# RWKV time mixing and differential attention with norms over 256 tokens

A Trainium2 kernel in Tile, and a series of changes to it. Each change is traced through the code, then its result is given.

The kernel normalises 256 tokens of width 2048 and runs an RWKV block in four head groups `j`: `prep` forms decays and masked products, `inverse` solves the 64-token triangular systems, and `scan` carries the state over four chunks. `post`, `to_k` and the `w_out` GEMM add the result to `acc`, a differential attention block follows over the same four groups, and a last norm scales the output. Every large GEMM streams weights through `wtile`, which splits each tile into an F32R high part and a remainder, and `gemm_tok` or `gemm_ch` sums three matmuls per pair into PSUM. Pool `base` stays open for the whole kernel, `next_stage` replaces the stage pool (`start`, `rwkv`, `diff`), and the eight PSUM banks are three `gm` and five `in` slots. Data dependences and slot releases order the engines; no semaphore is written by hand.

## The inputs

The reference program's inputs, by name, type and shape:

~~~text
x: float32 [1, 256, 2048]
norm_w: float32 [2, 2048]
rwkv_mu: float32 [1, 6, 2048]
rwkv_w_in: float32 [1, 2048, 8192]
rwkv_w0: float32 [1, 2048]
rwkv_w1: float32 [1, 2048, 96]
rwkv_w2: float32 [1, 96, 2048]
rwkv_a0: float32 [1, 2048]
rwkv_a1: float32 [1, 2048, 96]
rwkv_a2: float32 [1, 96, 2048]
rwkv_k_k: float32 [1, 2048]
rwkv_k_a: float32 [1, 2048]
rwkv_r_k: float32 [1, 32, 64]
rwkv_ln_w: float32 [1, 2048]
rwkv_ln_b: float32 [1, 2048]
rwkv_w_out: float32 [1, 2048, 2048]
diff_w_in: float32 [1, 2048, 8192]
diff_lambda: float32 [1, 4, 64]
diff_subln_w: float32 [1, 128]
diff_w_out: float32 [1, 2048, 2048]
final_norm_w: float32 [2048]
~~~

## The kernel

This version passes the check below.

~~~python
import math
from contextlib import ExitStack
import concourse.bass as bass
import concourse.tile as tile
from concourse import mybir
from concourse.masks import make_identity
from concourse._compat import with_exitstack
F32 = mybir.dt.float32
F32R = mybir.dt.float32r
AF = mybir.ActivationFunctionType
ALU = mybir.AluOpType
AX = mybir.AxisListType
P = 128
D = 2048
T = 256
NT = T // P
KT = D // P
C = 64
NCH = T // C
NG = 4
NPG = 4
LORA = 96
DECAY_HALF = 0.5 * math.exp(-0.5)
NORM_EPS = 1e-6
GN_EPS = 64e-5
SUBLN_EPS = 1e-5
LAMBDA_INIT = 0.8 - 0.6 * math.exp(-0.3 * 1)
N_DIFF_HEADS = 16
MASKED = 1e30
@with_exitstack
def rwkv_diff_trunk(ctx, tc, x, norm_w, mu, w_in, w0, w1, w2, a0, a1, a2, k_k, k_a, r_k, ln_w, ln_b,
                    w_out, d_w_in, d_lam, d_subw, d_w_out, fin_w, out):
    nc = tc.nc
    base = ctx.enter_context(tc.tile_pool(name="base", bufs=1))
    stage = ExitStack()
    pools = {"cur": stage.enter_context(tc.tile_pool(name="start", bufs=1))}
    psp = ctx.enter_context(tc.tile_pool(name="psp", bufs=1, space=bass.MemoryType.PSUM))
    dr = ctx.enter_context(tc.tile_pool(name="dr", bufs=1, space=bass.MemoryType.DRAM))
    uid = [0]
    def S(shape, tag, bufs=1, dt=F32):
        uid[0] += 1
        return base.tile(shape, dt, name=f"{tag}_{uid[0]}", tag=tag, bufs=bufs)
    def L(shape, tag, bufs=1, dt=F32):
        uid[0] += 1
        return pools["cur"].tile(shape, dt, name=f"{tag}_{uid[0]}", tag=tag, bufs=bufs)
    def next_stage(name):
        stage.close()
        pools["cur"] = stage.enter_context(tc.tile_pool(name=name, bufs=1))
    def G():
        uid[0] += 1
        return psp.tile([P, 512], F32, name=f"gm_{uid[0]}", tag="gm", bufs=3)
    def I():
        uid[0] += 1
        return psp.tile([P, 512], F32, name=f"in_{uid[0]}", tag="in", bufs=5)
    V, A, PE, DMA = nc.vector, nc.scalar, nc.tensor, nc.sync
    mm = PE.matmul
    xin = L([P, NT, D], "xin")
    xr = x[0].rearrange("(t p) d -> p t d", p=P)
    for t in range(NT):
        for q in range(2):
            DMA.dma_start(xin[:, t, q * 1024:(q + 1) * 1024], xr[:, t, q * 1024:(q + 1) * 1024])
    prm = L([P, P], "prm")
    DMA.dma_start(prm[0:32, :], norm_w.rearrange("l (k p) -> (l k) p", p=P))
    DMA.dma_start(prm[32:128, :], mu[0].rearrange("s (k p) -> (s k) p", p=P))
    prm2 = L([65, P], "prm2")
    DMA.dma_start(prm2[0:16, :], k_k[0].rearrange("(k p) -> k p", p=P))
    DMA.dma_start(prm2[16:32, :], k_a[0].rearrange("(k p) -> k p", p=P))
    DMA.dma_start(prm2[32:48, :], r_k[0].rearrange("(k h) n -> k (h n)", h=2))
    DMA.dma_start(prm2[48:64, :], a0[0].rearrange("(k p) -> k p", p=P))
    DMA.dma_start(prm2[64:65, :], d_subw)
    w1s = L([P, KT, LORA], "w1s")
    a1s = L([P, KT, LORA], "a1s")
    DMA.dma_start(w1s, w1[0].rearrange("(k p) e -> p k e", p=P))
    DMA.dma_start(a1s, a1[0].rearrange("(k p) e -> p k e", p=P))
    ident = S([P, P], "ident")
    make_identity(nc, ident)
    zeros = S([P, C], "zeros")
    nc.gpsimd.memset(zeros, 0.0)
    eps = S([P, 3], "eps")
    nc.gpsimd.memset(eps[:, 0:1], NORM_EPS)
    nc.gpsimd.memset(eps[:, 1:2], GN_EPS)
    nc.gpsimd.memset(eps[:, 2:3], SUBLN_EPS)
    ind = S([P, 2], "ind")
    nc.gpsimd.memset(ind, 0.0)
    nc.gpsimd.memset(ind[0:64, 0:1], 1.0)
    nc.gpsimd.memset(ind[64:128, 1:2], 1.0)
    mask = S([P, 2, C], "mask")
    nc.gpsimd.memset(mask, 1.0)
    for h in range(2):
        for i, op in ((0, ALU.is_gt), (1, ALU.is_ge)):
            m = mask[64 * h:64 * h + 64, i, :]
            nc.gpsimd.affine_select(out=m, in_=m, pattern=[[1, C]], compare_op=op, fill=0.0, base=0,
                                    channel_multiplier=-1)
    mtri = S([P, 2, 65], "mtri")
    nc.gpsimd.memset(mtri, 0.0)
    for h in range(2):
        m = mtri[64 * h:64 * h + 64, h, :]
        nc.gpsimd.memset(m, 1.0)
        nc.gpsimd.affine_select(out=m, in_=m, pattern=[[1, 65]], compare_op=ALU.is_ge, fill=0.0, base=-1,
                                channel_multiplier=-1)
        m = mtri[64 * h:64 * h + 32, h, :]
        V.tensor_scalar(m, m, -1.0, None, op0=ALU.add)
    zid = S([P, 16, 32], "zid")
    zid1 = L([P, 16, 32], "zid1")
    nc.gpsimd.memset(zid, 1.0)
    nc.gpsimd.memset(zid1, 1.0)
    nc.gpsimd.affine_select(out=zid, in_=zid, pattern=[[-2, 16], [1, 32]], compare_op=ALU.is_equal, fill=0.0,
                            base=0, channel_multiplier=0)
    nc.gpsimd.affine_select(out=zid1, in_=zid1, pattern=[[-2, 16], [1, 32]], compare_op=ALU.is_equal, fill=0.0,
                            base=-1, channel_multiplier=0)
    dup = L([P, 4], "dup")
    nc.gpsimd.memset(dup, 1.0)
    nc.gpsimd.affine_select(out=dup, in_=dup, pattern=[[-32, 4]], compare_op=ALU.is_ge, fill=0.0, base=-16,
                            channel_multiplier=1)
    nc.gpsimd.affine_select(out=dup, in_=dup, pattern=[[32, 4]], compare_op=ALU.is_ge, fill=0.0, base=31,
                            channel_multiplier=-1)
    odd = L([P, 1], "odd")
    V.tensor_reduce(odd, dup, axis=AX.X, op=ALU.add)
    V.tensor_tensor(zid1, zid1, zid, op=ALU.subtract)
    V.scalar_tensor_tensor(zid, zid1, odd, zid, op0=ALU.mult, op1=ALU.add)
    pps = I()
    PE.transpose(out=pps[:, 0:128], in_=prm, identity=ident)
    PE.transpose(out=pps[:, 128:193], in_=prm2, identity=ident[0:65, 0:65])
    par = S([P, 193], "par")
    V.tensor_copy(par, pps[:, 0:193])
    omu = S([P, 96], "omu")
    V.tensor_scalar(omu, par[:, 32:128], -1.0, 1.0, op0=ALU.mult, op1=ALU.add)
    der = S([P, 16 * 5 + 1], "der")
    kkc = par[:, 128:144]
    rkc = par[:, 160:176]
    nkk, hkk, hka, oka, ha0 = (der[:, 16 * i:16 * i + 16] for i in range(5))
    subw = der[:, 80:81]
    V.tensor_scalar(nkk, kkc, -1.0, None, op0=ALU.mult)
    V.tensor_scalar(hkk, kkc, 0.5, None, op0=ALU.mult)
    V.tensor_scalar(hka, par[:, 144:160], 0.5, None, op0=ALU.mult)
    V.tensor_scalar(oka, par[:, 144:160], -0.5, 1.0, op0=ALU.mult, op1=ALU.add)
    V.tensor_scalar(ha0, par[:, 176:192], 0.5, None, op0=ALU.mult)
    V.tensor_scalar(subw, par[:, 192:193], 0.5 * (1.0 - LAMBDA_INIT), None, op0=ALU.mult)
    def rms_scale(ss, n, tag):
        r = S([P, ss.shape[1]], tag)
        A.activation(r, ss, AF.Sqrt, bias=eps[:, 0:1], scale=1.0 / n)
        V.reciprocal(r, r)
        return r
    def wtile(w, k0, c0):
        with tc.high_priority(offset=100000):
            raw = S([P, 2, 512], "wraw", 3)
            DMA.dma_start(raw, w[k0 * P:(k0 + 2) * P, c0:c0 + 512].rearrange("(k p) c -> p k c", p=P))
            hi = S([P, 2, 512], "whi", 3, F32R)
            A.copy(hi, raw)
            lo = S([P, 2, 512], "wlo", 3, F32R)
            V.tensor_tensor(lo, raw, hi.bitcast(F32), op=ALU.subtract)
        return hi, lo
    def gemm_tok(xs, w, k0, c0):
        ps = [G(), G()]
        n = len(xs)
        for kp in range(0, n, 2):
            hi, lo = wtile(w, k0 + kp, c0)
            for i in range(2):
                xk = xs[kp + i]
                for t in range(NT):
                    sl = slice(t * P, (t + 1) * P)
                    first, last = kp + i == 0, kp + i == n - 1
                    mm(ps[t], xk[:, 0, sl], hi[:, i, :], start=first, stop=False)
                    mm(ps[t], xk[:, 0, sl], lo[:, i, :], start=False, stop=False)
                    mm(ps[t], xk[:, 1, sl], hi[:, i, :], start=False, stop=last)
        return ps
    def gemm_ch(xs, w, k0, c0):
        ps = [G(), G()]
        n = len(xs)
        for kp in range(0, n, 2):
            hi, lo = wtile(w, k0 + kp, c0)
            for i in range(2):
                xk = xs[kp + i]
                for b in range(4):
                    o = ps[b // 2][:, (b % 2) * T:(b % 2 + 1) * T]
                    sl = slice(b * P, (b + 1) * P)
                    first = kp + i == 0 and b % 2 == 0
                    last = kp + i == n - 1 and b % 2 == 1
                    mm(o, hi[:, i, sl], xk[:, 0, :], start=first, stop=False)
                    mm(o, hi[:, i, sl], xk[:, 1, :], start=False, stop=False)
                    mm(o, lo[:, i, sl], xk[:, 0, :], start=False, stop=last)
        return ps
    ss0 = S([P, NT], "ss0")
    ht = S([P, KT, T + 1], "big")
    V.memset(ht[:, :, 0:1], 0.0)
    for t in range(NT):
        sq = L([P, D], "sq")
        A.activation(sq, xin[:, t, :], AF.Square, accum_out=ss0[:, t:t + 1])
    rs0 = rms_scale(ss0, D, "rs0")
    for t in range(NT):
        V.tensor_scalar(xin[:, t, :], xin[:, t, :], rs0[:, t:t + 1], None, op0=ALU.mult)
    for kp in range(0, KT, 2):
        ps = I()
        for i in range(2):
            for t in range(NT):
                PE.transpose(out=ps[:, i * T + t * P:i * T + (t + 1) * P],
                             in_=xin[:, t, (kp + i) * P:(kp + i + 1) * P], identity=ident)
        for i in range(2):
            if i == 0:
                A.activation(ht[:, kp + i, 1:T + 1], ps[:, i * T:(i + 1) * T], AF.Copy,
                             scale=par[:, kp + i:kp + i + 1])
            else:
                V.tensor_scalar(ht[:, kp + i, 1:T + 1], ps[:, i * T:(i + 1) * T], par[:, kp + i:kp + i + 1], None,
                                op0=ALU.mult)
    def mix(path, k):
        col = path * 16 + k
        m1 = S([P, T], "mx1", 2)
        A.activation(m1, ht[:, k, 1:T + 1], AF.Copy, scale=omu[:, col:col + 1])
        xs = S([P, T], "mx2", 2)
        V.scalar_tensor_tensor(xs, ht[:, k, 0:T], par[:, 32 + col:33 + col], m1, op0=ALU.mult, op1=ALU.add)
        return xs
    def split(src, scale, scale_ap=None, xk=None):
        if xk is None:
            xk = S([P, 2, T], "xs", 18, F32R)
        s = scale if scale_ap is None else scale_ap
        A.activation(xk[:, 0, :], src, AF.Copy, scale=s)
        V.scalar_tensor_tensor(xk[:, 1, :], src, s, xk[:, 0, :].bitcast(F32), op0=ALU.mult, op1=ALU.subtract)
        return xk
    def mix_split(path):
        tiles = []
        for k in range(KT):
            xs = mix(path, k)
            xk = S([P, 2, T], "xs", 18, F32R)
            A.copy(xk[:, 0, :], xs)
            V.tensor_tensor(xk[:, 1, :], xs, xk[:, 0, :].bitcast(F32), op=ALU.subtract)
            tiles.append(xk)
        return tiles
    tw = S([LORA + 1, T], "tw")
    ta = S([LORA, T], "ta")
    nc.gpsimd.memset(tw[LORA:LORA + 1, :], 1.0)
    for path, wl, dst in ((1, w1s, tw), (4, a1s, ta)):
        ps = I()
        for k in range(KT):
            xs = mix(path, k)
            mm(ps[0:LORA, 0:T], wl[:, k, :], xs, start=(k == 0), stop=(k == KT - 1))
        if path == 1:
            A.activation(dst[0:LORA, :], ps[0:LORA, 0:T], AF.Tanh)
        else:
            V.tensor_copy(dst, ps[0:LORA, 0:T])
    next_stage("rwkv")
    bdt = [L([P, NCH, P], f"bdt{i}") for i in range(1)]
    kdt = [L([P, NCH, P], f"kdt{i}") for i in range(1)]
    vd = [L([P, NPG, P], f"vd{i}") for i in range(2)]
    ud = L([P, NPG, P], "ud")
    sd = L([P, NPG, P], "sd")
    zf = L([P, NPG * NCH, C], "zf")
    for t_ in bdt + kdt + vd + [ud, sd, zf]:
        nc.gpsimd.memset(t_, 0.0)
    rd = dr.tile([KT, P, T], F32, name="rd")
    vdr = dr.tile([T, D], F32, name="vdr")
    xs_r = mix_split(0)
    for j in range(NG):
        ps = gemm_ch(xs_r, w_in[0], 0, 512 * j)
        for i in range(2):
            ev = L([P, 512], "y", 8)
            A.copy(ev, ps[i])
            DMA.dma_start(rd[4 * j + 2 * i:4 * j + 2 * i + 2].rearrange("b p t -> p b t"),
                          ev.rearrange("p (b t) -> p b t", b=2))
    xs_v = mix_split(3)
    for j in range(NG):
        ps = gemm_tok(xs_v, w_in[0], 0, 2 * D + 512 * j)
        for t in range(NT):
            ev = L([P, 512], "y", 8)
            A.copy(ev, ps[t])
            DMA.dma_start(vdr[t * P:(t + 1) * P, 512 * j:512 * j + 512], ev)
    xs_k = mix_split(2)
    kt_ = S([P, KT, T], "acc")
    ys = {}
    bon = {}
    def chunks(ap):
        return ap.rearrange("p (c t) -> p c t", c=NCH)
    def prep(j):
        w2s = L([LORA + 1, 512], "w2s")
        DMA.dma_start(w2s[0:LORA, :], w2[0, :, 512 * j:512 * j + 512])
        DMA.dma_start(w2s[LORA:LORA + 1, :], w0[0:1, 512 * j:512 * j + 512])
        a2s = L([LORA, 512], "a2s")
        DMA.dma_start(a2s, a2[0, :, 512 * j:512 * j + 512])
        th = L([P, NT, 512], "th")
        for t in range(NT):
            ps = I()
            mm(ps, tw[:, t * P:(t + 1) * P], w2s, start=True, stop=True)
            A.activation(th[:, t, :], ps, AF.Tanh, scale=0.5)
        V.tensor_scalar(th, th, 1.0, None, op0=ALU.add)
        nb = I()
        nbv = nb[:, 0:32].rearrange("p (e t q h) -> p e t q h", e=2, t=NT, q=NPG)
        for q in range(NPG):
            b = 4 * j + q
            sq = L([P, T], "sq", 2)
            A.activation(sq, kt_[:, b, :], AF.Square, scale=kkc[:, b:b + 1])
            for t in range(NT):
                mm(nbv[:, 0, t, q, :], sq[:, t * P:(t + 1) * P], ind, start=True, stop=True)
        rn = L([P, NT, NPG, 2], "rn", 2)
        V.tensor_scalar(rn, nbv[:, 0], 1e-24, None, op0=ALU.max)
        V.reciprocal(rn, rn)
        rns = L([P, NPG, NCH], "rns", 2)
        for h in range(2):
            for e in range(2):
                V.tensor_copy(rns[64 * h:64 * h + 64].rearrange("p q (t e) -> p q t e", e=2)[:, :, :, e],
                              rn[64 * e:64 * e + 64, :, :, h].rearrange("p t q -> p q t"))
        dcy = L([P, NPG, NCH - 1], "dcy", 2)
        ws = L([P, NPG, NCH, C], "ws")
        art, gks, gbr, bks = [], [], [], []
        bps = I()
        bpv = bps[:, 0:16].rearrange("p (t q h) -> p t q h", t=NT, q=NPG)
        for q in range(NPG):
            b = 4 * j + q
            kb = kt_[:, b, :]
            rt = L([P, T], "rt", 1)
            DMA.dma_start(rt, rd[b])
            zps = I()
            mm(zps[:, 0:T], a2s[:, q * P:(q + 1) * P], ta, start=True, stop=True)
            ti = L([P, T], "ti", 1)
            A.activation(ti, zps[:, 0:T], AF.Tanh, bias=ha0[:, b:b + 1], scale=0.5)
            lps = I()
            for t in range(NT):
                mm(lps[:, 130 * t:130 * t + 130], th[:, t, q * P:(q + 1) * P], mtri.rearrange("p h j -> p (h j)"),
                   start=True, stop=True)
            pp = L([P, NCH, 65], "pp", 1)
            pi = L([P, NCH, 65], "pi", 1)
            A.activation(pp.rearrange("p c j -> p (c j)"), lps[:, 0:260], AF.Exp, scale=-DECAY_HALF)
            A.activation(pi.rearrange("p c j -> p (c j)"), lps[:, 0:260], AF.Exp, scale=DECAY_HALF)
            V.tensor_tensor(dcy[:, q, :], pp[:, 0:3, 64], pi[:, 1:4, 0], op=ALU.mult)
            e2 = L([P, T], "e2", 1)
            V.scalar_tensor_tensor(chunks(e2), chunks(ti), 1.0, pi[:, :, 1:65], op0=ALU.add, op1=ALU.mult)
            kf = L([P, T], "kf", 1)
            A.activation(kf, ti, AF.Identity, bias=oka[:, b:b + 1], scale=hka[:, b:b + 1])
            V.tensor_tensor(kf, kf, kb, op=ALU.mult)
            ar = L([P, NCH, 2, C], "art", 4)
            V.scalar_tensor_tensor(ar[:, :, 0, :], chunks(kb), nkk[:, b:b + 1], pp[:, :, 0:64], op0=ALU.mult,
                                   op1=ALU.mult)
            V.tensor_tensor(ar[:, :, 1, :], chunks(rt), pp[:, :, 1:65], op=ALU.mult)
            bd, kd = bdt[0], kdt[0]
            for h in range(2):
                s = slice(64 * h, 64 * h + 64)
                V.scalar_tensor_tensor(bd[s, :, s], chunks(kb)[s], hkk[s, b:b + 1], chunks(e2)[s], op0=ALU.mult,
                                       op1=ALU.mult)
                V.tensor_tensor(kd[s, :, s], chunks(kf)[s], pi[s, :, 1:65], op=ALU.mult)
            pr = L([P, T], "sq", 2)
            V.scalar_tensor_tensor(pr, rt, rkc[:, b:b + 1], kf, op0=ALU.mult, op1=ALU.mult)
            for t in range(NT):
                mm(bpv[:, t, q, :], pr[:, t * P:(t + 1) * P], ind, start=True, stop=True)
            gb = I()
            gk = I()
            for src, ps in ((bd, gb), (kd, gk)):
                for c in range(NCH):
                    mm(ps[:, c * P:(c + 1) * P], src[:, c, :], ar[:, c, :, :].rearrange("p a t -> p (a t)"),
                       start=True, stop=True)
            gkm = L([P, NCH, 2, C], "gkm", 4)
            V.tensor_tensor(gkm.rearrange("p c a t -> p c (a t)"), gk.rearrange("p (c t) -> p c t", c=NCH),
                            mask.rearrange("p a t -> p (a t)").unsqueeze(1).broadcast_to([P, NCH, P]), op=ALU.mult)
            gbm = L([P, NCH, C], "gbm", 4)
            gbv = gb.rearrange("p (c a t) -> p c a t", c=NCH, a=2)
            V.tensor_tensor(gbm, gbv[:, :, 1, :], mask[:, 1, :].unsqueeze(1).broadcast_to([P, NCH, C]), op=ALU.mult)
            V.tensor_tensor(ws[:, q], gbv[:, :, 0, :], rns[:, q, :].unsqueeze(2).broadcast_to([P, NCH, C]),
                            op=ALU.mult)
            bk = L([P, NCH, 2, C], "bks", 4)
            for e, src in ((0, bd), (1, kd)):
                tp = I()
                tpv = tp.rearrange("p (c n) -> p c n", c=NCH)
                for c in range(NCH):
                    PE.transpose(out=tpv[:, c, :], in_=src[:, c, :], identity=ident)
                A.copy(bk[0:64, :, e, :], tpv[0:64, :, 0:64])
                V.tensor_copy(bk[64:128, :, e, :], tpv[64:128, :, 64:128])
            art.append(ar)
            gks.append(gkm)
            gbr.append(gbm)
            bks.append(bk)
        bo = L([P, NT, NPG, 2], "bon", 3)
        V.tensor_copy(bo, bpv)
        bon[j] = bo
        return dict(art=art, gk=gks, gb=gbr, bk=bks, ws=ws, rns=rns, dcy=dcy)
    def inverse(j, g):
        ws = g["ws"].rearrange("p q c t -> p (q c) t")
        wp = L([P, 32, 32], "wp")
        for q in range(4):
            s = slice(32 * q, 32 * q + 32)
            o = 32 * (q % 2)
            V.transpose(out=wp[s], in_=ws[s, :, o:o + 32].rearrange("p c t -> p t c").unsqueeze(2)
                        .broadcast_to([32, 32, 2, 16]))
        zp = L([P, 16, 32], "zp")
        V.tensor_copy(zp, zid)
        for t in range(31, 0, -1):
            c0 = t // 2
            n = 16 - c0
            tmp = L([P, 136], "itmp", 1)
            tv = tmp[:, 0:n * t].rearrange("p (n i) -> p n i", n=n)
            V.tensor_tensor(tv, wp[:, t, 0:t].unsqueeze(1).broadcast_to([P, n, t]),
                            zp[:, c0:16, t:t + 1].broadcast_to([P, n, t]), op=ALU.mult)
            V.tensor_tensor(zp[:, c0:16, 0:t], zp[:, c0:16, 0:t], tv, op=ALU.add)
        for q in range(4):
            s = slice(32 * q, 32 * q + 32)
            o = 32 * (q % 2)
            V.transpose(out=zf[s, :, o:o + 32].rearrange("p c (k d) -> p k d c", d=2), in_=zp[s])
        zt = L([P, 16, 32], "zp")
        for q in (0, 2):
            s = slice(32 * q, 32 * q + 32)
            V.transpose(out=zt[s], in_=zf[s, :, 0:32])
        m1p = I()
        m1 = L([P, 16, 32], "wp")
        for pc in range(16):
            for h in range(2):
                s, d = slice(64 * h, 64 * h + 32), slice(64 * h + 32, 64 * h + 64)
                mm(m1p[d, pc * 32:pc * 32 + 32], ws[s, pc, 32:64], zt[s, pc, :], start=True, stop=True)
        A.copy(m1[32:64], m1p[32:64].rearrange("p (c t) -> p c t", c=16))
        V.tensor_copy(m1[96:128], m1p[96:128].rearrange("p (c t) -> p c t", c=16))
        zps = I()
        for pc in range(16):
            for h in range(2):
                s, d = slice(64 * h, 64 * h + 32), slice(64 * h + 32, 64 * h + 64)
                mm(zps[s, pc * 32:pc * 32 + 32], m1[d, pc, :], zf[d, pc, 32:64], start=True, stop=True)
        A.copy(zf[0:32, :, 32:64], zps[0:32].rearrange("p (c t) -> p c t", c=16))
        V.tensor_copy(zf[64:96, :, 32:64], zps[64:96].rearrange("p (c t) -> p c t", c=16))
    def scan(j, g):
        y = [L([P, 512], "y", 8) for _ in range(NT)]
        prev = None
        for c in range(NCH):
            vt, ut = vd[c % 2], ud
            vsrc = vdr[c * C:(c + 1) * C, 512 * j:512 * j + 512].rearrange("s (q h n) -> s q h n", q=NPG, h=2)
            for h in range(2):
                s = slice(64 * h, 64 * h + 64)
                DMA.dma_start(vt[s, :, s], vsrc[:, :, h, :])
            xy = I()
            xyv = xy.rearrange("p (q n) -> p q n", q=NPG)
            for q in range(NPG):
                mm(xyv[:, q, :], g["gk"][q][:, c].rearrange("p a t -> p (a t)"), vt[:, q, :], start=(q == 0),
                   stop=False)
            if c > 0:
                for q in range(NPG):
                    mm(xyv[:, q, :], g["art"][q][:, c].rearrange("p a t -> p (a t)"), sd[:, q, :], start=False,
                       stop=False)
            mm(xy[0:64, 0:2], zeros, zeros[:, 0:2], start=False, stop=True)
            xs = L([P, NPG, C], "xsc", 2)
            A.copy(xs[0:64], xyv[0:64, :, 0:64])
            V.tensor_copy(xs[64:128], xyv[0:64, :, 64:128])
            us = I()
            usv = us[:, 0:256].rearrange("p (q n) -> p q n", q=NPG)
            for q in range(NPG):
                for h in range(2):
                    s = slice(64 * h, 64 * h + 64)
                    mm(usv[s, q, :], zf[s, q * NCH + c, :], xs[s, q, :], start=True, stop=True)
            for h in range(2):
                s = slice(64 * h, 64 * h + 64)
                V.tensor_tensor(ut[s, :, s], usv[s], g["rns"][s, :, c:c + 1].broadcast_to([64, NPG, C]), op=ALU.mult)
            for q in range(NPG):
                mm(xyv[64:128, q, :], g["gb"][q][:, c, :], ut[:, q, :], start=False, stop=(q == NPG - 1))
            if c < NCH - 1:
                ds_ = I()
                dsv = ds_[:, 0:256].rearrange("p (q n) -> p q n", q=NPG)
                for e, op in ((1, vt), (0, ut)):
                    for q in range(NPG):
                        for h in range(2):
                            s = slice(64 * h, 64 * h + 64)
                            mm(dsv[s, q, :], g["bk"][q][s, c, e, :], op[s, q, s], start=(e == 1 and q == 0),
                               stop=(e == 0 and q == NPG - 1))
                st = L([P, NPG, C], "st", 2)
                dbc = g["dcy"][:, :, c:c + 1].broadcast_to([P, NPG, C])
                if prev is None:
                    V.tensor_tensor(st, dsv, dbc, op=ALU.mult)
                else:
                    V.tensor_tensor(st, dsv, prev, op=ALU.add)
                    V.tensor_tensor(st, st, dbc, op=ALU.mult)
                A.copy(sd[0:64, :, 0:64], st[0:64])
                V.tensor_copy(sd[64:128, :, 64:128], st[64:128])
                prev = st
            p0 = 64 * (c % 2)
            A.copy(y[c // 2][p0:p0 + 64, :], xy[64:128, :])
        ys[j] = y
    for j in range(NG):
        ps = gemm_ch(xs_k, w_in[0], 0, D + 512 * j)
        for i in range(2):
            A.copy(kt_[:, 4 * j + 2 * i:4 * j + 2 * i + 2, :].rearrange("p b t -> p (b t)"), ps[i])
        g = prep(j)
        inverse(j, g)
        scan(j, g)
    xs_g = mix_split(5)
    pw = S([P, 8, 512], "big")
    def bc_heads(ap, n=8):
        return ap.unsqueeze(2).broadcast_to([P, n, 512 // n])
    def post(j, gps):
        lnw, lnb, sq = pw[:, 0], pw[:, 1], pw[:, 2]
        DMA.dma_start(lnw, ln_w[0:1, 512 * j:512 * j + 512].broadcast_to([P, 512]))
        DMA.dma_start(lnb, ln_b[0:1, 512 * j:512 * j + 512].broadcast_to([P, 512]))
        outs = []
        for t in range(NT):
            gt = pw[:, 3 + t]
            A.activation(gt, gps[t], AF.Tanh, scale=0.5)
            V.scalar_tensor_tensor(gt, gt, 1.0, gps[t], op0=ALU.add, op1=ALU.mult)
            y = ys[j][t]
            yv = y.rearrange("p (h n) -> p h n", h=8)
            mn = L([P, 8], "mn", 2)
            V.tensor_reduce(mn, yv, axis=AX.X, op=ALU.add)
            V.tensor_scalar(mn, mn, -1.0 / 64, None, op0=ALU.mult)
            V.tensor_tensor(yv, yv, bc_heads(mn), op=ALU.add)
            A.activation(sq, y, AF.Square)
            vr = L([P, 8], "vr", 2)
            V.tensor_reduce(vr, sq.rearrange("p (h n) -> p h n", h=8), axis=AX.X, op=ALU.add)
            A.activation(vr, vr, AF.Sqrt, bias=eps[:, 1:2], scale=1.0 / 64)
            V.reciprocal(vr, vr)
            V.tensor_tensor(yv, yv, bc_heads(vr), op=ALU.mult)
            V.tensor_tensor(y, y, lnw, op=ALU.mult)
            vn = pw[:, 5 + t]
            DMA.dma_start(vn, vdr[t * P:(t + 1) * P, 512 * j:512 * j + 512])
            vnv = vn.rearrange("p (h n) -> p h n", h=8)
            V.tensor_tensor(vnv, vnv, bc_heads(bon[j][:, t].rearrange("p q h -> p (q h)")), op=ALU.mult)
            V.tensor_tensor(vn, vn, lnb, op=ALU.add)
            V.tensor_tensor(y, y, vn, op=ALU.add)
            V.tensor_tensor(y, y, gt, op=ALU.mult)
            outs.append(y)
        return outs
    def to_k(outs):
        tiles = []
        for kp in range(2):
            ps = I()
            for i in range(2):
                for t in range(NT):
                    PE.transpose(out=ps[:, i * T + t * P:i * T + (t + 1) * P],
                                 in_=outs[t][:, (2 * kp + i) * P:(2 * kp + i + 1) * P], identity=ident)
            for i in range(2):
                tiles.append(split(ps[:, i * T:(i + 1) * T], 0.5))
        return tiles
    for j in range(NG):
        gps = gemm_tok(xs_g, w_in[0], 0, 3 * D + 512 * j)
        ys[j] = post(j, gps)
    acc = S([P, NT, D], "acc")
    for t in range(NT):
        DMA.dma_start(acc[:, t, :], xr[:, t, :])
    ss1 = S([P, NT, 4], "ss1")
    xt = []
    for half in range(2):
        for cb in range(4):
            if cb == 0:
                yt = to_k(ys[2 * half]) + to_k(ys[2 * half + 1])
                if half == 1:
                    next_stage("diff")
            ps = gemm_tok(yt, w_out[0], 8 * half, 512 * cb)
            for t in range(NT):
                a = acc[:, t, 512 * cb:512 * cb + 512]
                V.tensor_tensor(a, ps[t], a, op=ALU.add)
                if half == 1:
                    sq = L([P, 512], "psq", 1)
                    A.activation(sq, a, AF.Square, accum_out=ss1[:, t, cb:cb + 1])
            if half == 1:
                for kp in range(2):
                    tp = I()
                    for i in range(2):
                        k = 4 * cb + 2 * kp + i
                        for t in range(NT):
                            PE.transpose(out=tp[:, i * T + t * P:i * T + (t + 1) * P],
                                         in_=acc[:, t, k * P:(k + 1) * P], identity=ident)
                    for i in range(2):
                        k = 4 * cb + 2 * kp + i
                        xt.append(split(tp[:, i * T:(i + 1) * T], None, par[:, 16 + k:17 + k],
                                        None if k < 8 else L([P, 2, T], "xt", 8, F32R)))
    def row_scale(ss, tag):
        tot = L([P, NT], tag + "t")
        V.tensor_reduce(tot, ss, axis=AX.X, op=ALU.add)
        return rms_scale(tot, D, tag)
    rs1 = row_scale(ss1, "rs1")
    rsh = L([P, NT], "rsh")
    V.tensor_scalar(rsh, rs1, 0.5, None, op0=ALU.mult)
    ones = L([P, P], "ones")
    nc.gpsimd.memset(ones, 1.0)
    rbp = I()
    for t in range(NT):
        dg = L([P, P], "dg", 2)
        V.tensor_scalar(dg, ident, rs1[:, t:t + 1], None, op0=ALU.mult)
        mm(rbp[:, t * P:(t + 1) * P], ones, dg, start=True, stop=True)
    rb = L([P, 2, T], "rb")
    V.tensor_scalar(rb[:, 0, :], rbp[:, 0:T], 0.125, None, op0=ALU.mult)
    V.tensor_copy(rb[:, 1, :], rbp[:, 0:T])
    dl = L([P, 4, 64], "dl")
    DMA.dma_start(dl.rearrange("p a b -> p (a b)"),
                  d_lam[0].rearrange("a b -> (a b)").unsqueeze(0).broadcast_to([P, 256]))
    lv = L([P, 2, 64], "lv")
    dlv = dl.rearrange("p (e a) b -> p e a b", a=2)
    V.tensor_tensor(lv, dlv[:, :, 0, :], dlv[:, :, 1, :], op=ALU.mult)
    ls = L([P, 2], "ls")
    V.tensor_reduce(ls, lv, axis=AX.X, op=ALU.add)
    A.activation(ls, ls, AF.Exp)
    nlam = L([P, 1], "nlam")
    V.tensor_tensor(nlam, ls[:, 1:2], ls[:, 0:1], op=ALU.subtract)
    V.tensor_scalar(nlam, nlam, -LAMBDA_INIT, None, op0=ALU.add)
    dist = L([P, 384], "dist")
    disti = L([P, 384], "disti", 1, mybir.dt.int32)
    nc.gpsimd.iota(disti[:, 0:128], pattern=[[-1, 128]], base=0, channel_multiplier=1)
    nc.gpsimd.iota(disti[:, 128:384], pattern=[[-1, 256]], base=128, channel_multiplier=1)
    nc.gpsimd.tensor_copy(dist, disti)
    nc.gpsimd.affine_select(out=dist[:, 0:128], in_=dist[:, 0:128], pattern=[[-1, 128]], compare_op=ALU.is_ge,
                            fill=MASKED, base=0, channel_multiplier=1)
    nc.gpsimd.affine_select(out=dist[:, 128:384], in_=dist[:, 128:384], pattern=[[-1, 256]], compare_op=ALU.is_ge,
                            fill=MASKED, base=128, channel_multiplier=1)
    segs = ((0, 128), (128, 384))
    yt2 = []
    yth = [S([P, 8, 2, T], "big", 1, F32R), L([P, 8, 2, T], "yt2", 1, F32R)]
    for j in range(NG):
        qk = []
        for e in range(2):
            ps = gemm_ch(xt, d_w_in[0], 0, e * D + 512 * j)
            dst = L([P, 4, T], ("qt", "kt2")[e], 2)
            for i in range(2):
                V.tensor_tensor(dst[:, 2 * i:2 * i + 2, :], ps[i].rearrange("p (b t) -> p b t", b=2),
                                rb[:, e, :].unsqueeze(1).broadcast_to([P, 2, T]), op=ALU.mult)
            qk.append(dst)
        qt, kt2 = qk
        ps = gemm_tok(xt, d_w_in[0], 0, 2 * D + 512 * j)
        vv = []
        for t in range(NT):
            v_ = L([P, 512], "vv", 4)
            A.activation(v_, ps[t], AF.Copy, scale=rs1[:, t:t + 1])
            vv.append(v_)
        ps = gemm_tok(xt, d_w_in[0], 0, 3 * D + 512 * j)
        gg = []
        for t in range(NT):
            g_ = L([P, 512], "gt", 2)
            A.activation(g_, ps[t], AF.Tanh, scale=rsh[:, t:t + 1])
            V.scalar_tensor_tensor(g_, g_, 1.0, ps[t], op0=ALU.add, op1=ALU.mult)
            gg.append(g_)
        po = [I(), I()]
        ssq = L([P, NT, 4], "ssq", 2)
        i0 = L([P, NT, 4], "i0", 2)
        osq = L([P, P], "osq")
        for h in range(4):
            slope = 2.0 ** (-8.0 * (4 * j + h + 1) / N_DIFF_HEADS)
            sc = L([P, 2, 384], "sc", 2)
            for m in range(2):
                s = slice(64 * m, 64 * m + 64)
                sp = I()
                mm(sp[:, 0:128], qt[s, h, 0:128], kt2[s, h, 0:128], start=True, stop=True)
                mm(sp[:, 128:384], qt[s, h, 128:256], kt2[s, h, :], start=True, stop=True)
                V.scalar_tensor_tensor(sc[:, m, :], dist, -slope, sp[:, 0:384], op0=ALU.mult, op1=ALU.add)
            mx = L([P, NT, 2], "mxx", 2)
            for t, (b0, b1) in enumerate(segs):
                V.tensor_reduce(mx[:, t, :], sc[:, :, b0:b1], axis=AX.X, op=ALU.max)
            V.tensor_scalar(mx, mx, -1.0, None, op0=ALU.mult)
            sm = L([P, NT, 2], "sm", 2)
            for t, (b0, b1) in enumerate(segs):
                for m in range(2):
                    A.activation(sc[:, m, b0:b1], sc[:, m, b0:b1], AF.Exp, bias=mx[:, t, m:m + 1],
                                 accum_out=sm[:, t, m:m + 1])
            ri = L([P, NT, 2], "ri", 2)
            V.reciprocal(ri, sm)
            V.tensor_copy(i0[:, :, h], ri[:, :, 0])
            cf = L([P, NT], "cf", 2)
            V.scalar_tensor_tensor(cf, sm[:, :, 0], nlam, ri[:, :, 1], op0=ALU.mult, op1=ALU.mult)
            at = L([P, 384], "at", 2)
            for t, (b0, b1) in enumerate(segs):
                V.scalar_tensor_tensor(at[:, b0:b1], sc[:, 1, b0:b1], cf[:, t:t + 1], sc[:, 0, b0:b1], op0=ALU.mult,
                                       op1=ALU.add)
            tp = I()
            for i in range(3):
                PE.transpose(out=tp[:, i * P:(i + 1) * P], in_=at[:, i * P:(i + 1) * P], identity=ident)
            att = L([P, 384], "att", 2)
            A.copy(att, tp[:, 0:384])
            hs = slice(h * P, (h + 1) * P)
            mm(po[0][:, hs], att[:, 0:128], vv[0][:, hs], start=True, stop=True)
            mm(po[1][:, hs], att[:, 128:256], vv[0][:, hs], start=True, stop=False)
            mm(po[1][:, hs], att[:, 256:384], vv[1][:, hs], start=False, stop=True)
            for t in range(NT):
                A.activation(osq, po[t][:, hs], AF.Square, scale=i0[:, t, h:h + 1], accum_out=ssq[:, t, h:h + 1])
        A.activation(ssq, ssq, AF.Sqrt, bias=eps[:, 2:3], scale=1.0 / 128)
        V.reciprocal(ssq, ssq)
        V.tensor_tensor(ssq, ssq, i0, op=ALU.mult)
        V.tensor_tensor(ssq, ssq, rs1.unsqueeze(2).broadcast_to([P, NT, 4]), op=ALU.mult)
        yo = []
        for t in range(NT):
            y = L([P, 512], "y", 4)
            for h in range(4):
                hs = slice(h * P, (h + 1) * P)
                V.scalar_tensor_tensor(y[:, hs], po[t][:, hs], ssq[:, t, h:h + 1], gg[t][:, hs], op0=ALU.mult,
                                       op1=ALU.mult)
            yo.append(y)
        for kp in range(2):
            ps = I()
            for i in range(2):
                for t in range(NT):
                    PE.transpose(out=ps[:, i * T + t * P:i * T + (t + 1) * P],
                                 in_=yo[t][:, (2 * kp + i) * P:(2 * kp + i + 1) * P], identity=ident)
            for i in range(2):
                yk = yth[j // 2][:, 4 * (j % 2) + 2 * kp + i]
                src = ps[:, i * T:(i + 1) * T]
                A.activation(yk[:, 0, :], src, AF.Copy, scale=subw)
                V.scalar_tensor_tensor(yk[:, 1, :], src, subw, yk[:, 0, :].bitcast(F32), op0=ALU.mult,
                                       op1=ALU.subtract)
                yt2.append(yk)
    ss2 = L([P, NT, 4], "ss2")
    for half in range(2):
        for cb in range(4):
            ps = gemm_tok(yt2[8 * half:8 * half + 8], d_w_out[0], 8 * half, 512 * cb)
            for t in range(NT):
                a = acc[:, t, 512 * cb:512 * cb + 512]
                V.tensor_tensor(a, ps[t], a, op=ALU.add)
                if half == 1:
                    sq = L([P, 512], "psq", 1)
                    A.activation(sq, a, AF.Square, accum_out=ss2[:, t, cb:cb + 1])
    rs2 = row_scale(ss2, "rs2")
    orr = out[0].rearrange("(t p) d -> p t d", p=P)
    for q in range(4):
        sl = slice(512 * q, 512 * q + 512)
        fw = L([P, 512], "gt", 2)
        DMA.dma_start(fw, fin_w[sl].unsqueeze(0).broadcast_to([P, 512]))
        for t in range(NT):
            V.scalar_tensor_tensor(acc[:, t, sl], acc[:, t, sl], rs2[:, t:t + 1], fw, op0=ALU.mult, op1=ALU.mult)
            DMA.dma_start(orr[:, t, sl], acc[:, t, sl])
    stage.close()
_INS = ['x', 'norm_w', 'rwkv_mu', 'rwkv_w_in', 'rwkv_w0', 'rwkv_w1', 'rwkv_w2', 'rwkv_a0', 'rwkv_a1', 'rwkv_a2',
        'rwkv_k_k', 'rwkv_k_a', 'rwkv_r_k', 'rwkv_ln_w', 'rwkv_ln_b', 'rwkv_w_out', 'diff_w_in', 'diff_lambda',
        'diff_subln_w', 'diff_w_out', 'final_norm_w']
_OUTS = [((1, 256, 2048), 'float32')]
def kernel(**inputs):
    import numpy as _np
    import concourse.bacc as _bacc
    import concourse.tile as _tile
    from concourse import mybir as _mybir
    from concourse.bass_utils import run_bass_kernel_spmd as _run
    nc = _bacc.Bacc("TRN2", target_bir_lowering=False, num_devices=1)
    arrays, args = {}, []
    for name in _INS:
        a = _np.ascontiguousarray(inputs[name])
        arrays[f"in_{name}_dram"] = a
        args.append(nc.dram_tensor(f"in_{name}_dram", a.shape, _mybir.dt.from_np(a.dtype), kind="ExternalInput").ap())
    for i, (shape, dtype) in enumerate(_OUTS):
        dt = _mybir.dt.from_np(_np.dtype(dtype))
        args.append(nc.dram_tensor(f"out_{i}_dram", shape, dt, kind="ExternalOutput").ap())
    with _tile.TileContext(nc) as tc:
        rwkv_diff_trunk(tc, *args)
    r = _run(nc, [arrays], core_ids=[0])
    got = tuple(r.results[0][f"out_{i}_dram"] for i in range(len(_OUTS)))
    return got[0]
~~~

## The check

Each version is built for the chip and then run in the instruction-level simulator with its race detector on. The run must end, and the outputs must be finite and agree with the reference within bounds. A version can fail by a data race (a PSUM bank conflict among them), a semaphore race, a deadlock, NaN or inf, wrong values, a read of memory that it has not written, or a refusal by the build. The simulator fills memory that was never written with NaN and refuses most reads of bytes that still belong to an earlier tile. Tile gives a tile its slot at its first write; tiles of one tag take their slots in the order in which the code first writes them, while other ready work may be reordered; a deadlock over slots is found when the kernel is built.

## Change 1, to the kernel above

~~~diff
--- before.py
+++ after.py
@@ -142,13 +142,12 @@
         V.reciprocal(r, r)
         return r
     def wtile(w, k0, c0):
-        with tc.high_priority(offset=100000):
-            raw = S([P, 2, 512], "wraw", 3)
-            DMA.dma_start(raw, w[k0 * P:(k0 + 2) * P, c0:c0 + 512].rearrange("(k p) c -> p k c", p=P))
-            hi = S([P, 2, 512], "whi", 3, F32R)
-            A.copy(hi, raw)
-            lo = S([P, 2, 512], "wlo", 3, F32R)
-            V.tensor_tensor(lo, raw, hi.bitcast(F32), op=ALU.subtract)
+        raw = S([P, 2, 512], "wraw", 3)
+        DMA.dma_start(raw, w[k0 * P:(k0 + 2) * P, c0:c0 + 512].rearrange("(k p) c -> p k c", p=P))
+        hi = S([P, 2, 512], "whi", 3, F32R)
+        A.copy(hi, raw)
+        lo = S([P, 2, 512], "wlo", 3, F32R)
+        V.tensor_tensor(lo, raw, hi.bitcast(F32), op=ALU.subtract)
         return hi, lo
     def gemm_tok(xs, w, k0, c0):
         ps = [G(), G()]
@@ -252,7 +251,7 @@
     for j in range(NG):
         ps = gemm_ch(xs_r, w_in[0], 0, 512 * j)
         for i in range(2):
-            ev = L([P, 512], "y", 8)
+            ev = S([P, 512], "ev", 2)
             A.copy(ev, ps[i])
             DMA.dma_start(rd[4 * j + 2 * i:4 * j + 2 * i + 2].rearrange("b p t -> p b t"),
                           ev.rearrange("p (b t) -> p b t", b=2))
@@ -260,7 +259,7 @@
     for j in range(NG):
         ps = gemm_tok(xs_v, w_in[0], 0, 2 * D + 512 * j)
         for t in range(NT):
-            ev = L([P, 512], "y", 8)
+            ev = S([P, 512], "ev", 2)
             A.copy(ev, ps[t])
             DMA.dma_start(vdr[t * P:(t + 1) * P, 512 * j:512 * j + 512], ev)
     xs_k = mix_split(2)
@@ -353,14 +352,15 @@
             V.tensor_tensor(gbm, gbv[:, :, 1, :], mask[:, 1, :].unsqueeze(1).broadcast_to([P, NCH, C]), op=ALU.mult)
             V.tensor_tensor(ws[:, q], gbv[:, :, 0, :], rns[:, q, :].unsqueeze(2).broadcast_to([P, NCH, C]),
                             op=ALU.mult)
+            tp = I()
+            tpv = tp.rearrange("p (c e n) -> p c e n", c=NCH, e=2)
+            for c in range(NCH):
+                for e, src in ((0, bd), (1, kd)):
+                    for h in range(2):
+                        s = slice(64 * h, 64 * h + 64)
+                        PE.transpose(out=tpv[s, c, e, :], in_=src[s, c, s], identity=ident[s, s])
             bk = L([P, NCH, 2, C], "bks", 4)
-            for e, src in ((0, bd), (1, kd)):
-                tp = I()
-                tpv = tp.rearrange("p (c n) -> p c n", c=NCH)
-                for c in range(NCH):
-                    PE.transpose(out=tpv[:, c, :], in_=src[:, c, :], identity=ident)
-                A.copy(bk[0:64, :, e, :], tpv[0:64, :, 0:64])
-                V.tensor_copy(bk[64:128, :, e, :], tpv[64:128, :, 64:128])
+            A.copy(bk.rearrange("p c e n -> p (c e n)"), tp)
             art.append(ar)
             gks.append(gkm)
             gbr.append(gbm)
~~~

The change drops `high_priority` in `wtile`, moves the `ev` staging tiles to a two-slot tag in `base`, and forms `bk` from 64×64 transposes through one `tp`. Two things are to be checked: whether `base` with the two `ev` slots fits in SBUF beside the `rwkv` pool, and whether the transposes fill `tp` with the diagonal blocks in `bk`'s layout.

Padded to 32 bytes, `base` holds per partition 36,864 bytes of weight tags, 36,864 of `xs`, 16,448 of `big`, 16,384 of `acc`, 4,096 of `mx1` and `mx2`, 2,048 of `tw` and `ta`, 2,048 of `zid` and 3,584 of small tiles: 118,336. The line `ev = S([P, 512], "ev", 2)` adds 4,096. The Trainium skill, page "SBUF — State Buffer", gives 224 − 16 = 208 KiB, or 212,992 bytes, so at most 90,560 remain.

Moving `ev` out takes nothing from `rwkv`, because `scan` still asks for `L([P, 512], "y", 8)`. That pool needs 16,384 for `y`, 24,576 for `art`, `gkm` and `bks`, 20,480 for five tags of 4,096, 24,576 for twelve of 2,048 and 7,456 for the rest: 93,472. It is at least 2,912 bytes too large.

The transposes cover `tp` in `bk`'s order, but for h = 1 they begin at PSUM partition 64, while the compiler back end wants partition 0 for these F32 transposing matmuls. That second fault comes later, because pools are placed before the back end receives instructions.

Verdict: the build refuses it.

Result: the version was refused by the build.

~~~text
ValueError: Not enough space for pool "rwkv" with 91.28125 kb per partition, max_allocated=0 in MemoryType.SB. There was 88.28125 kb per partition left
  Pool allocated at kernel.py:48
  line 725, in kernel: rwkv_diff_trunk(tc, *args)
~~~

## Change 2, to the kernel above

~~~diff
--- before.py
+++ after.py
@@ -142,13 +142,12 @@
         V.reciprocal(r, r)
         return r
     def wtile(w, k0, c0):
-        with tc.high_priority(offset=100000):
-            raw = S([P, 2, 512], "wraw", 3)
-            DMA.dma_start(raw, w[k0 * P:(k0 + 2) * P, c0:c0 + 512].rearrange("(k p) c -> p k c", p=P))
-            hi = S([P, 2, 512], "whi", 3, F32R)
-            A.copy(hi, raw)
-            lo = S([P, 2, 512], "wlo", 3, F32R)
-            V.tensor_tensor(lo, raw, hi.bitcast(F32), op=ALU.subtract)
+        raw = S([P, 2, 512], "wraw", 3)
+        DMA.dma_start(raw, w[k0 * P:(k0 + 2) * P, c0:c0 + 512].rearrange("(k p) c -> p k c", p=P))
+        hi = S([P, 2, 512], "whi", 3, F32R)
+        A.copy(hi, raw)
+        lo = S([P, 2, 512], "wlo", 3, F32R)
+        V.tensor_tensor(lo, raw, hi.bitcast(F32), op=ALU.subtract)
         return hi, lo
     def gemm_tok(xs, w, k0, c0):
         ps = [G(), G()]
@@ -353,14 +352,15 @@
             V.tensor_tensor(gbm, gbv[:, :, 1, :], mask[:, 1, :].unsqueeze(1).broadcast_to([P, NCH, C]), op=ALU.mult)
             V.tensor_tensor(ws[:, q], gbv[:, :, 0, :], rns[:, q, :].unsqueeze(2).broadcast_to([P, NCH, C]),
                             op=ALU.mult)
+            tp = I()
+            tpv = tp.rearrange("p (c e n) -> p c e n", c=NCH, e=2)
+            for c in range(NCH):
+                for e, src in ((0, bd), (1, kd)):
+                    for h in range(2):
+                        s = slice(64 * h, 64 * h + 64)
+                        PE.transpose(out=tpv[s, c, e, :], in_=src[s, c, s], identity=ident[s, s])
             bk = L([P, NCH, 2, C], "bks", 4)
-            for e, src in ((0, bd), (1, kd)):
-                tp = I()
-                tpv = tp.rearrange("p (c n) -> p c n", c=NCH)
-                for c in range(NCH):
-                    PE.transpose(out=tpv[:, c, :], in_=src[:, c, :], identity=ident)
-                A.copy(bk[0:64, :, e, :], tpv[0:64, :, 0:64])
-                V.tensor_copy(bk[64:128, :, e, :], tpv[64:128, :, 64:128])
+            A.copy(bk.rearrange("p c e n -> p (c e n)"), tp)
             art.append(ar)
             gks.append(gkm)
             gbr.append(gbm)
@@ -396,7 +396,7 @@
             s = slice(32 * q, 32 * q + 32)
             V.transpose(out=zt[s], in_=zf[s, :, 0:32])
         m1p = I()
-        m1 = L([P, 16, 32], "wp")
+        m1 = L([P, 16, 32], "m1")
         for pc in range(16):
             for h in range(2):
                 s, d = slice(64 * h, 64 * h + 32), slice(64 * h + 32, 64 * h + 64)
~~~

The change drops `high_priority` in `wtile`, forms `bk` from 64×64 transposes through one `tp`, and gives `m1` in `inverse` its own tag. Two things are to be checked: whether the transposes fill `tp` with the diagonal blocks in `bk`'s layout, and whether the `rwkv` pool with a separate `m1` slot fits in SBUF beside `base`.

Sixteen transposes of 64 × 64 write `tpv[s, c, e, :]` for four `c`, two `e` and two `h`, which is every element of the 128 × 512 `tp` in the order of `bk`. For h = 1 the output begins at PSUM partition 64, and the compiler back end takes these F32 transposing matmuls only with their output at partition 0. This is a fault, but the back end sees it only after the pools have been placed.

`wp` keeps 4,096 bytes, since its own tile is `[P, 32, 32]`, so `m1 = L([P, 16, 32], "m1")` adds a full 2,048. Before that, `rwkv` has 16,384 for `y`, 24,576 for `art`, `gkm` and `bks`, 20,480 for five tags of 4,096, 24,576 for twelve of 2,048 and 7,456 for the rest: 93,472. With `m1` it needs 95,520.

`base` holds 118,336 bytes: 36,864 of weights, 36,864 of `xs`, 16,448 of `big`, 16,384 of `acc` and 11,776 of others. From 208 KiB, 212,992 bytes, at most 94,656 remain. The pool is at least 864 bytes too large, so placement stops first.

Verdict: the build refuses it.

Result: the version was refused by the build.

~~~text
ValueError: Not enough space for pool "rwkv" with 93.28125 kb per partition, max_allocated=0 in MemoryType.SB. There was 92.28125 kb per partition left
  Pool allocated at kernel.py:48
  line 725, in kernel: rwkv_diff_trunk(tc, *args)
~~~

## Change 3, to the kernel above

~~~diff
--- before.py
+++ after.py
@@ -142,13 +142,12 @@
         V.reciprocal(r, r)
         return r
     def wtile(w, k0, c0):
-        with tc.high_priority(offset=100000):
-            raw = S([P, 2, 512], "wraw", 3)
-            DMA.dma_start(raw, w[k0 * P:(k0 + 2) * P, c0:c0 + 512].rearrange("(k p) c -> p k c", p=P))
-            hi = S([P, 2, 512], "whi", 3, F32R)
-            A.copy(hi, raw)
-            lo = S([P, 2, 512], "wlo", 3, F32R)
-            V.tensor_tensor(lo, raw, hi.bitcast(F32), op=ALU.subtract)
+        raw = S([P, 2, 512], "wraw", 3)
+        DMA.dma_start(raw, w[k0 * P:(k0 + 2) * P, c0:c0 + 512].rearrange("(k p) c -> p k c", p=P))
+        hi = S([P, 2, 512], "whi", 3, F32R)
+        A.copy(hi, raw)
+        lo = S([P, 2, 512], "wlo", 3, F32R)
+        V.tensor_tensor(lo, raw, hi.bitcast(F32), op=ALU.subtract)
         return hi, lo
     def gemm_tok(xs, w, k0, c0):
         ps = [G(), G()]
~~~

The change removes the `high_priority` block in `wtile`, so weight loads and splits are scheduled at ordinary priority. Two things are to be checked: whether every reuse of a `wraw`, `whi` or `wlo` slot waits only on work that can run before it, and whether the three `gm` slots can still be freed for each pair that `gemm_tok` and `gemm_ch` take.

`wtile` fills three slots per tag in call order. `raw` is freed by `A.copy(hi, raw)` and the subtraction, `hi` and `lo` by the matmuls of their own `kp` trip, so the call three later waits for matmuls printed before it. One wait points forward in the code: `bon` has 3 slots for 4 tiles, so `bo` for j = 3 waits until `post(0, ...)` has read `bon[0]`. `prep`, `inverse` and `scan` never call `wtile`, so the weights for `xs_g` follow directly on those of the last `gemm_ch(xs_k, ...)`. That GEMM frees the 16 `xs` slots without needing `bo`, and `pw` takes the `big` slot once `mix_split(5)` has read `ht`. `post(0, ...)` can therefore run before the waiting copy.

A GEMM takes two of three `gm` slots. The next one's first tile takes the third, and its second waits for an evacuation such as `A.copy(ev, ps[i])`, the copy into `kt_`, the two reads of `gps[t]`, or `V.tensor_tensor(a, ps[t], a, op=ALU.add)`. None of these reads a later GEMM, so every pair is freed.

Verdict: it passes the check.

Result: the version passed the check.

## Change 4, on top of change 3

~~~diff
--- before.py
+++ after.py
@@ -517,13 +517,15 @@
             for i in range(2):
                 tiles.append(split(ps[:, i * T:(i + 1) * T], 0.5))
         return tiles
+    yt = []
     for j in range(NG):
         gps = gemm_tok(xs_g, w_in[0], 0, 3 * D + 512 * j)
-        ys[j] = post(j, gps)
+        yt += post(j, gps)
+    next_stage("diff")
     acc = S([P, NT, D], "acc")
     for t in range(NT):
         DMA.dma_start(acc[:, t, :], xr[:, t, :])
-    ss1 = S([P, NT, 4], "ss1")
+    ss1 = L([P, NT, 4], "ss1")
     xt = []
     for half in range(2):
         for cb in range(4):
~~~

The change gathers the results of `post` in `yt`, calls `next_stage("diff")` right after that loop, and allocates `ss1` from the stage pool. Two things are to be checked: whether the `ys` tiles of the `rwkv` pool still own their bytes when `to_k` reads them, and whether `ss1` still belongs to an open pool after the `next_stage("diff")` inside the `half` loop.

`post` works in place and returns the tiles that `scan` stored by `ys[j] = y`, so `to_k(ys[2 * half])` reads the same `y` tiles after `rwkv` is closed. A tile is released only after all its accessors. The first `diff` pool holds only `ss1`, and `ss1` is first written in half 1 from `a`, which is downstream of every `to_k`. That wait has no circle.

At half 1, `next_stage("diff")` closes that pool and opens a second one on its space, whose tiles wait for `ss1`. `ss1` is released after `row_scale(ss1, "rs1")`. That reads what `A.activation(sq, a, AF.Square, accum_out=ss1[:, t, cb:cb + 1])` writes, and `sq` is tile `psq` of the second pool. So `psq` waits for `ss1`, and `ss1` for the instruction writing `psq`.

The `xt` tiles with k >= 8 are in that pool too. In the first `gemm_ch(xt, ...)`, trips kp = 8, 10 and 12 keep all three `whi` slots and kp = 14 waits; its `raw` and two later loads hold all three `wraw` slots. Nothing can move.

Verdict: it deadlocks.

Result: the version deadlocked.

~~~text
DeadlockException: Deadlock detected!
Tile whi_1524_7818 (needed by I-7819, InstTensorCopy from kernel.py::148) is waiting for a slot of tag 'whi' of pool 'base' (bufs=3); all of that tag's slots are held by whi_1515_7728, whi_1518_7758, whi_1521_7788.
Tile wraw_1535_7911 (needed by I-7912, InstDMACopy from kernel.py::146) is waiting for a slot of tag 'wraw' of pool 'base' (bufs=3); all of that tag's slots are held by wraw_1523_7816, wraw_1529_7851, wraw_1532_7881.
If the tiles on a line above must be live at the same time, raise bufs= for their tag or give some of them another tag.
  line 725, in kernel: with _tile.TileContext(nc) as tc:
~~~

## Change 5, on top of change 3

~~~diff
--- before.py
+++ after.py
@@ -548,8 +548,7 @@
                                          in_=acc[:, t, k * P:(k + 1) * P], identity=ident)
                     for i in range(2):
                         k = 4 * cb + 2 * kp + i
-                        xt.append(split(tp[:, i * T:(i + 1) * T], None, par[:, 16 + k:17 + k],
-                                        None if k < 8 else L([P, 2, T], "xt", 8, F32R)))
+                        xt.append(split(tp[:, i * T:(i + 1) * T], None, par[:, 16 + k:17 + k]))
     def row_scale(ss, tag):
         tot = L([P, NT], tag + "t")
         V.tensor_reduce(tot, ss, axis=AX.X, op=ALU.add)
@@ -681,6 +680,8 @@
                 V.scalar_tensor_tensor(yk[:, 1, :], src, subw, yk[:, 0, :].bitcast(F32), op0=ALU.mult,
                                        op1=ALU.subtract)
                 yt2.append(yk)
+    fw = L([P, D], "fw")
+    DMA.dma_start(fw, fin_w.unsqueeze(0).broadcast_to([P, D]))
     ss2 = L([P, NT, 4], "ss2")
     for half in range(2):
         for cb in range(4):
@@ -693,12 +694,11 @@
                     A.activation(sq, a, AF.Square, accum_out=ss2[:, t, cb:cb + 1])
     rs2 = row_scale(ss2, "rs2")
     orr = out[0].rearrange("(t p) d -> p t d", p=P)
-    for q in range(4):
-        sl = slice(512 * q, 512 * q + 512)
-        fw = L([P, 512], "gt", 2)
-        DMA.dma_start(fw, fin_w[sl].unsqueeze(0).broadcast_to([P, 512]))
-        for t in range(NT):
-            V.scalar_tensor_tensor(acc[:, t, sl], acc[:, t, sl], rs2[:, t:t + 1], fw, op0=ALU.mult, op1=ALU.mult)
+    for t in range(NT):
+        for q in range(2):
+            sl = slice(1024 * q, 1024 * q + 1024)
+            V.scalar_tensor_tensor(acc[:, t, sl], acc[:, t, sl], rs2[:, t:t + 1], fw[:, sl], op0=ALU.mult,
+                                   op1=ALU.mult)
             DMA.dma_start(orr[:, t, sl], acc[:, t, sl])
     stage.close()
 _INS = ['x', 'norm_w', 'rwkv_mu', 'rwkv_w_in', 'rwkv_w0', 'rwkv_w1', 'rwkv_w2', 'rwkv_a0', 'rwkv_a1', 'rwkv_a2',
~~~

The change puts all sixteen `xt` tiles in the `xs` tag, loads `fin_w` once into a full-width `fw`, and writes the output in 1024-column pieces. Two things are to be checked: whether the 18 `xs` slots serve `yt` and `xt` together without a cycle of waits, and whether the `diff` pool with `fw` fits in SBUF beside `base`.

In half 1 the `xs` tag serves eight `yt` tiles and then sixteen `xt` tiles, four per `cb`. The eight `yt` tiles of half 0 are freed by the GEMMs of half 0. Ten `xt` tiles, k = 0 to 9, fit beside the eight live `yt`, and k = 10 waits until `gemm_tok(yt, w_out[0], 8 * half, 512 * cb)` at cb = 3 has read `yt`. That GEMM needs `yt`, weights and `gm` slots. The `gm` slots of cb = 2 are freed by `V.tensor_tensor(a, ps[t], a, op=ALU.add)`, which reads no `xt`. It runs, frees eight slots, and all sixteen `xt` stay within 18. No later line takes an `xs` slot.

Without the `xt` tag `diff` loses 8 × 2,048 = 16,384 bytes, and `fw` adds 8,192: 93,248 − 16,384 + 8,192 = 85,056. `base` holds 118,336 of about 212,800 usable bytes and leaves about 94,500, so the pool fits with more than 9,000 bytes to spare. One DMA fills all 2048 columns of `fw`, and two pieces of 1024 for each `t` cover `acc` after `rs2` exists.

Verdict: it passes the check.

Result: the version passed the check.

## Change 6, on top of change 5

~~~diff
--- before.py
+++ after.py
@@ -548,7 +548,8 @@
                                          in_=acc[:, t, k * P:(k + 1) * P], identity=ident)
                     for i in range(2):
                         k = 4 * cb + 2 * kp + i
-                        xt.append(split(tp[:, i * T:(i + 1) * T], None, par[:, 16 + k:17 + k]))
+                        xt.append(split(tp[:, i * T:(i + 1) * T], None, par[:, 16 + k:17 + k],
+                                        None if k < 8 else L([P, 2, T], "xt", 8, F32R)))
     def row_scale(ss, tag):
         tot = L([P, NT], tag + "t")
         V.tensor_reduce(tot, ss, axis=AX.X, op=ALU.add)
~~~

The change gives the `xt` tiles with `k >= 8` their own eight-slot `xt` tag in the `diff` pool again, while the full-width `fw` stays. Two things are to be checked: whether the `diff` pool holding `xt`, `yt2` and `fw` fits in SBUF beside `base`, and whether the `xs` slots cover `yt` and the first eight `xt` tiles until their last reads.

The `diff` pool now holds `xt` at 8 × 2,048 = 16,384 bytes, `yt2` at 16,384, and `qt`, `kt2`, `vv`, `y` and `fw` at 8,192 each, which is 73,728. `sc` takes 6,144 and `gt`, still used for `g_`, 4,096. `at` and `att` take 6,144, `psq` and `rb` 4,096, `dist` and `disti` 3,072, `dg` and `dl` 2,048, and `ones`, `lv` and `osq` 1,536. Twelve small tags add 576. The sum is 101,440 bytes per partition.

`base` keeps 118,336: 36,864 of weights, 36,864 of `xs`, 16,448 of `big`, 16,384 of `acc` and 11,776 of others. The Trainium skill, page "SBUF — State Buffer", leaves 208 KiB, or 212,992 bytes, beside the descriptor scratch. That is at most 94,656 for `diff`, which is at least 6,784 too little. A pool reserves every tag for as long as it is open, so it does not help that `fw` is read only at the end.

The `xs` slots are enough: eight `yt` tiles of half 1 and eight `xt` tiles make 16 of 18. Placement of `diff` refuses the build.

Verdict: the build refuses it.

Result: the version was refused by the build.

~~~text
ValueError: Not enough space for pool "diff" with 99.0625 kb per partition, max_allocated=0 in MemoryType.SB. There was 92.28125 kb per partition left
  Pool allocated at kernel.py:48
  line 725, in kernel: rwkv_diff_trunk(tc, *args)
~~~

## Change 7, on top of change 3

~~~diff
--- before.py
+++ after.py
@@ -590,7 +590,6 @@
                             fill=MASKED, base=128, channel_multiplier=1)
     segs = ((0, 128), (128, 384))
     yt2 = []
-    yth = [S([P, 8, 2, T], "big", 1, F32R), L([P, 8, 2, T], "yt2", 1, F32R)]
     for j in range(NG):
         qk = []
         for e in range(2):
@@ -675,7 +674,7 @@
                     PE.transpose(out=ps[:, i * T + t * P:i * T + (t + 1) * P],
                                  in_=yo[t][:, (2 * kp + i) * P:(2 * kp + i + 1) * P], identity=ident)
             for i in range(2):
-                yk = yth[j // 2][:, 4 * (j % 2) + 2 * kp + i]
+                yk = L([P, 2, T], "yt2", 16, F32R)
                 src = ps[:, i * T:(i + 1) * T]
                 A.activation(yk[:, 0, :], src, AF.Copy, scale=subw)
                 V.scalar_tensor_tensor(yk[:, 1, :], src, subw, yk[:, 0, :].bitcast(F32), op0=ALU.mult,
~~~

The change drops the two `yth` buffers and takes each `yk` as its own tile from a sixteen-slot `yt2` tag in the `diff` pool. Two things are to be checked: whether the `diff` pool with sixteen `yt2` slots fits in SBUF beside `base`, and whether all sixteen `yk` tiles keep their slots until `gemm_tok` with `d_w_out` has read them.

`yk = L([P, 2, T], "yt2", 16, F32R)` makes a tile of 2 × 256 × 4 = 2,048 bytes, and sixteen slots take 32,768. The version it starts from had one `yt2` buffer of 16,384 in this pool and put the other half in `base` under `big`. The other `diff` tags sum to 76,864: 16,384 for `xt`, 32,768 for `qt`, `kt2`, `vv` and `y`, 6,144 for `sc`, and 21,568 for the rest. The pool needs 109,632 bytes per partition.

`base` gives nothing back. `big` stays 16,448 bytes because `ht = S([P, KT, T + 1], "big")` sets its size, so `base` holds 118,336. From 224 − 16 = 208 KiB, or 212,992 bytes, at most 94,656 remain. The pool exceeds that by at least 14,976.

The slots themselves would serve. Four `j`, two `kp` and two `i` make sixteen requests on sixteen slots, so none is reused before `gemm_tok(yt2[8 * half:8 * half + 8], d_w_out[0], 8 * half, 512 * cb)` reads it. The pool cannot be placed, so the build is refused.

Verdict: the build refuses it.

Result: the version was refused by the build.

~~~text
ValueError: Not enough space for pool "diff" with 107.0625 kb per partition, max_allocated=0 in MemoryType.SB. There was 92.28125 kb per partition left
  Pool allocated at kernel.py:48
  line 723, in kernel: rwkv_diff_trunk(tc, *args)
~~~

## Change 8, on top of change 3

~~~diff
--- before.py
+++ after.py
@@ -410,10 +410,10 @@
         A.copy(zf[0:32, :, 32:64], zps[0:32].rearrange("p (c t) -> p c t", c=16))
         V.tensor_copy(zf[64:96, :, 32:64], zps[64:96].rearrange("p (c t) -> p c t", c=16))
     def scan(j, g):
-        y = [L([P, 512], "y", 8) for _ in range(NT)]
+        y = [L([P, 512], "y", 4) for _ in range(NT)]
         prev = None
         for c in range(NCH):
-            vt, ut = vd[c % 2], ud
+            vt, ut = vd[c % 2], ud[c % 2]
             vsrc = vdr[c * C:(c + 1) * C, 512 * j:512 * j + 512].rearrange("s (q h n) -> s q h n", q=NPG, h=2)
             for h in range(2):
                 s = slice(64 * h, 64 * h + 64)
~~~

The change requests `scan`'s `y` tiles with four buffers in place of eight and selects `ut` as `ud[c % 2]`. Two things are to be checked: whether `ud[c % 2]` names a full tile that `ut[s, :, s]` and `ut[:, q, :]` can index, and whether the `y` tag has slots for every tile in `ys` until `post` and `to_k` have read it.

`ud = L([P, NPG, P], "ud")` is one tile; only `vd` is a list of two. `ud[c % 2]` therefore indexes the tile's partition dimension and names one partition's row with two dimensions left, `[NPG, P]`. `ut[s, :, s]` puts three indices on it. This is a fault, but it stands inside the loop over `c`, after the first statement of `scan`.

That first statement is `y = [L([P, 512], "y", 4) for _ in range(NT)]`. `L` takes it from the current pool, `rwkv`. In the same pool both staging loops have already made tiles with `ev = L([P, 512], "y", 8)`, sixteen of them, before `scan(0, g)` is reached. Tiles of one tag in one pool share one set of `bufs` slots, so the tag has a single slot count. It was fixed at 8, and the request for 4 contradicts it. `ys` also keeps 4 × 2 = 8 of these tiles for `post` and `to_k`, twice the four requested.

The contradiction arises as soon as `scan` asks for its first `y`, so tracing stops there, ahead of any use of `ut`.

Verdict: the build refuses it.

Result: the version was refused by the build.

~~~text
AssertionError: In a pool, same tags must have the same bufs, align_bytes and offset, but bufs 4 != 8 or align_bytes 32 != 32 or offset None != None for y
  line 724, in kernel: rwkv_diff_trunk(tc, *args)
  line 473, in rwkv_diff_trunk: scan(j, g)
  line 413, in scan: y = [L([P, 512], "y", 4) for _ in range(NT)]
  line 45, in L: return pools["cur"].tile(shape, dt, name=f"{tag}_{uid[0]}", tag=tag, bufs=bufs)
~~~
